# A change to a kernel

A Trainium2 kernel in raw Bass. Each change is traced through the code before it is run; then its result is given, and at the end why.

## The inputs

From the reference program:

~~~python
D_MODEL = 1024
BATCH = 1
SEQ = 512
DEPTH = 2
N_MIXERS = 2
EPS = 1e-6
ATTN_HEADS = 16
ATTN_KV_HEADS = 4
ATTN_HEAD_DIM = D_MODEL // ATTN_HEADS
ATTN_GROUP = ATTN_HEADS // ATTN_KV_HEADS
WINDOW = 128
BLOCK = 128
ROPE_THETA = 500000.0
ROPE_DIM = ATTN_HEAD_DIM // 4
Q_W = ATTN_HEADS * ATTN_HEAD_DIM
KV_W = ATTN_KV_HEADS * ATTN_HEAD_DIM
MEM_LEN = 256
MEM_HEADS = 4
MEM_HEAD_DIM = 128
MEM_W = MEM_HEADS * MEM_HEAD_DIM
LRU_WIDTH = D_MODEL
LRU_BLOCKS = 8
LRU_BLOCK_DIM = LRU_WIDTH // LRU_BLOCKS
LRU_C = 8.0
CONV_WIDTH = 4
CONV_LEFT = (CONV_WIDTH - 1) // 2
ATTN_IN_W = Q_W + 2 * KV_W + MEM_W
LRU_IN_W = 2 * LRU_WIDTH + MEM_W
MIX_OUT_W = Q_W + MEM_W
D_FF = 4 * D_MODEL
NEG = -1e30
GRID_W = 64
WIN_H_MAX = 8
WIN_W = 16
COL_BLOCK = 16
COL_SLAB = 32
NA_HEADS = 8
NA_HEAD_DIM = 64
NA_WIDTH = NA_HEADS * NA_HEAD_DIM
GLA_HEADS = 4
GLA_DK = 64
GLA_DV = 128
GLA_QK_WIDTH = GLA_HEADS * GLA_DK
GLA_V_WIDTH = GLA_HEADS * GLA_DV
GLA_GATE_RANK = 16
GLA_TAU = 16.0
def setup_inputs(seed=0):
    out = dict(first_inputs(seed))
    for name, value in second_inputs(seed + 1).items():
        if name != "x":
            out[name + "_2"] = value
    return out
def setup_inputs(seed=0):
    import zlib
    import numpy as np
    out = dict(_drawn_inputs(seed))
    spreads = {}
    factors = {'mem_norm': 7.019,
     'attn_sinks': 8.0,
     'lru_ba': 36.867,
     'lru_bx': 8.0,
     'ffn1_norm_2': 4.528,
     'na_rpb_2': 3.245,
     'na_gain_2': 16.299,
     'gla_gain_2': 27.004,
     'ffn2_norm_2': 6.389,
     'b_gate_f_2': 2.939,
     'b_gate_b_2': 2.746}
    for name, (base, spread) in spreads.items():
        noise = np.random.default_rng([zlib.crc32(name.encode()), seed]).standard_normal(out[name].shape)
        drawn = base * np.exp(spread * noise) if base else spread * noise
        out[name] = __import__('jax').numpy.asarray(drawn.astype(out[name].dtype))
    for name, factor in factors.items():
        out[name] = (out[name] * factor).astype(out[name].dtype)
    return out
~~~

## The kernel

This version passes the check below. Parts that the changes do not touch are left out, as marked.

~~~python
import math
import numpy as np
import concourse.bass as bass
from concourse import mybir
F32 = mybir.dt.float32
F32R = mybir.dt.float32r
I32 = mybir.dt.int32
U8 = mybir.dt.uint8
ALU = mybir.AluOpType
ACT = mybir.ActivationFunctionType
AX_X = mybir.AxisListType.X
P = 128
D = 1024
DT = D // P
S = 512
SB = S // P
# ... lines 17 to 25 left out
CB = 16
# ... lines 27 to 29 left out
GLA_HEADS, GLA_DK, GLA_DV = 4, 64, 128
GLA_TAU = 16.0
NEG = -1e30
SLAB_T = 16
# ... lines 34 to 48 left out
    def __init__(self, name, kind, slabs, tiles, blocks, layer=None, group=None, norm=None, next_norm=None, src=None,
                 alpha=None, last=False, ntile=None):
        self.name, self.kind, self.slabs, self.tiles, self.blocks = name, kind, slabs, tiles, blocks
        self.ktiles = tiles // blocks
        self.layer, self.group, self.src, self.alpha, self.ntile = layer, group, src, alpha, ntile
        self.norm = norm
        self.next_norm = next_norm
        self.last = last
def plan():
# ... lines 58 to 64 left out
        ph.append(Phase(f"in1_{l}", "proj", ntile // 2, 16, 2, norm=norm, layer=l, ntile=ntile))
# ... lines 66 to 74 left out
    for l in range(DEPTH):
        for f in range(2):
# ... lines 77 to 81 left out
            if f == 0:
                ph.append(Phase(f"in2_{l}", "proj", 12, 16, 2, norm=norm, layer=2 + l, ntile=24))
                ph.append(Phase(f"out2_{l}", "resid", 4, 16, 2, src="mix", alpha=1.0, last=True, next_norm=norm + 1,
                                layer=2 + l))
                norm += 1
    at = dict(slab=0, hid=0, swi=0)
    for p in ph:
        p.at = dict(at)
        at["slab"] += p.slabs
        if p.kind == "relu2":
            at["hid"] += p.slabs * p.blocks
        if p.kind == "swiglu":
            at["hid"] += p.slabs
            at["swi"] += p.slabs
# ... lines 96 to 100 left out
MID = 4
def gained(n):
    return n - (n > MID)
STEPS = [256, 128] + LEVELS
NSTEP = len(STEPS)
# ... lines 106 to 112 stand in the diff
    if H == 128:
        return [((2 * d + m) * P, (2 * m + d) * P, (2 * m + 1 - d) * P, P) for d in range(2) for m in range(2)]
    return [(m * 256, (m + 2 * d) * P, (2 - 2 * d) * P, 256) for m in range(2)]
def program(nc, a, out):
    def sem(name):
        return nc.alloc_semaphore(name)
    base = 16512
    KB = 1024
# ... lines 121 to 127 left out
    w_hi = at("w_hi", [2, SLAB_T * P], F32R, o_spl)
    w_lo = at("w_lo", [2, SLAB_T * P], F32R, o_spl + 16 * KB)
# ... lines 130 to 137 left out
    proj = at("proj", [24, S], F32, o_big)
# ... lines 139 to 146 left out
    mixG_hi = at("mixG_hi", [4, S], F32R, o_big + 64 * KB)
    mixG_lo = at("mixG_lo", [4, S], F32R, o_big + 72 * KB)
# ... lines 149 to 174 left out
    vtok_g = at("vtok_g", [SB, GLA_HEADS * GLA_DV], F32, o_big + 32 * KB)
    gy = at("gy", [2, 2, S], F32, o_big + 48 * KB)
    gl = at("gl", [2, 2, S], F32, o_big + 56 * KB)
    gfin = at("gfin", [2, 2, S], F32, o_big)
# ... lines 179 to 195 left out
    ones = const("ones", [P])
# ... lines 197 to 200 left out
    tmp = const("tmp", [2, S])
# ... lines 202 to 215 left out
    eps_c = const("eps_c", [1])
# ... lines 217 to 220 left out
    def v(name, i=0, n=1):
        return vec[:, VEC[name] + i:VEC[name] + i + n]
    mem_rms = tmp[:, 0, 0:MEM]
    ps = nc.alloc_psum_tensor("ps", [P, 8, BANK], F32)
# ... lines 225 to 232 left out
    mm_done = sem("mm_done")
# ... lines 234 to 258 left out
    esink_done = sem("esink_done")
# ... lines 260 to 263 left out
    rec_done = sem("rec_done")
# ... lines 265 to 298 left out
    fac_ready = sem("fac_ready")
    a_psum = sem("a_psum")
    a_read = sem("a_read")
    go_psum = sem("go_psum")
    gsq_done = sem("gsq_done")
# ... lines 304 to 309 stand in the diff
    cv0 = sem("cv0")
    xch = sem("xch")
    xc_ready = sem("xc_ready")
    g_mm = sem("g_mm")
    te_done = sem("te_done")
# ... lines 315 to 332 left out
    g_step = sem("g_step")
    gy_ready = sem("gy_ready")
    out_st = sem("out_st")
    Q = 4
    EV0 = 2 * Q
    def wait_all_dense(eng, slab):
        eng.wait_ge(evac, EV0 + Q * slab)
    class Unit:
        pass
    def window_units():
        us = []
# ... lines 344 to 363 left out
    def memory_units(l):
        us = []
# ... lines 366 to 380 left out
    def near_units(l):
        us = []
# ... lines 383 to 405 left out
    SECTIONS = {"window": window_units(), "mem0": memory_units(0), "mem1": memory_units(1),
                "near0": near_units(0), "near1": near_units(1)}
    un = fin = 0
    for name, us in SECTIONS.items():
# ... lines 410 to 457 left out
    def _(pool):
# ... lines 459 to 463 left out
        def squares(n, wait):
            if n:
                pool.wait_ge(ss_mm, n)
            wait(0)
            pool.tensor_tensor(ssq[:], x[:, 0, :], x[:, 0, :], ALU.mult).then_inc(ssq_ready, 1)
            with pool.Fori(1, DT) as m:
                wait(m)
                pool.wait_ge(ssq_ready, m + DT * n)
                pool.wait_ge(const_in, 16)
                pool.tensor_tensor(sq[:], tile(m), tile(m), ALU.mult).then_inc(sq_done, 1)
                pool.wait_ge(sq_done, m + (DT - 1) * n)
                pool.tensor_tensor(ssq[:], ssq[:], sq[:], ALU.add).then_inc(ssq_ready, 1)
# ... lines 476 to 493 left out
        def near(p, l):
            us = SECTIONS[f"near{l}"]
            wait_all_dense(pool, p.at["slab"] + p.slabs)
# ... lines 497 to 506 left out
            for j in range(NCB):
                off = NA_OFF[j] + 16
                var = {0: 0, -16: 2}.get(NA_OFF[j], 1)
                if j >= 2:
                    pool.wait_ge(s_read, us[2 * j - 3].n + 1)
# ... lines 512 to 532 left out
        def exponents(l):
            pool.wait_ge(gs_done, l + 1)
            pool.wait_ge(o_psum, SECTIONS[f"near{l}"][-1].n + 1)
            for s, H in enumerate(STEPS):
# ... lines 537 to 539 left out
                for part in range(2):
                    for f in range(2):
                        to = dec[:, s % 2, part, f, :].rearrange("p (n u h) -> p n u h", u=2, h=H)
                        for u in range(2):
                            d = 1 - (part + u) % 2
                            sums = gsum[:, d, f, :]
                            half = sums.rearrange("p (n u h) -> p n u h", u=2, h=H)[:, :, u, :]
                            m = H - 1 + d
                            mid = sums.rearrange("p (n h) -> p n h", h=2 * H)[:, :, m:m + 1].to_broadcast([P, nb, H])
                            last = pool.tensor_tensor(to[:, :, u, :], (half, mid)[1 - u], (mid, half)[1 - u],
                                                      ALU.subtract)
                last.then_inc(diff_done, 1)
        for p in PHASES:
            if p.kind == "gates":
                gelu_arguments(p)
            if p.kind == "proj" and p.layer >= 2:
                near(p, p.layer - 2)
                exponents(p.layer - 2)
            if p.name == "up2_0_0_0":
                squares(MID + 1, lambda m: pool.wait_ge(x_new, m + 1))
            if p.name in ("up2_0_0_0", "up2_1_0_0"):
                load_tables(p, int(p.name[4]))
            if p.kind == "resid" and p.last:
                e = Q // p.blocks
                squares(p.next_norm, lambda m: pool.wait_ge(evac, e * m + (EV0 + Q * p.at["slab"] + e)))
    TERMS = ((0, 0), (0, 1), (1, 0))
    @blk.tensor
    def _(pe):
        def token_rms(n):
            pe.wait_ge(ssq_ready, DT * (n + 1))
# ... lines 570 to 595 stand in the diff
            wait_all_dense(pe, p.at["slab"] - 1)
            for q in range(2):
                pe.wait_ge(lo_done, p.at["slab"] + q + 1)
                for m in range(2):
                    for k in range(4):
                        for n, (wp, xp) in enumerate(TERMS):
                            kk = 4 * q + k
                            last = pe.matmul(ps[:, 4 + m, :], (mem_hi, mem_lo)[xp][:, kk, m * P:(m + 1) * P],
                                             (w_hi, w_lo)[wp][:, q, k * BANK:(k + 1) * BANK],
                                             start=(kk == 0 and n == 0), stop=(kk == 7 and n == 2))
                last.then_inc(mm_done, Q)
        def attention(us):
            def scores(u):
                if u is not us[0]:
                    pe.wait_ge(s_read, u.n)
                for i in range(4):
                    o = score_ps(u, i)
                    if u.kind == "near":
                        o = o.rearrange("p (r c) -> p r c", c=SLAB_C)
                    last = pe.matmul(o, u.q[i], u.k[i], start=True, stop=True)
                last.then_inc(s_ready, 1)
            def turn_probs(u):
                pe.wait_ge(exp_done, u.n + 1)
                if u is not us[0]:
# ... lines 620 to 625 left out
            def weigh(u):
                pe.wait_ge(pt_ready, u.n + 1)
                if u is not us[0]:
# ... lines 629 to 634 left out
            def turn_out(u):
                if u.kind == "near":
                    pe.wait_ge(on_ready, u.nf + 1)
                else:
                    pe.wait_ge(o_ready, u.n + 1)
                if u.f > us[0].f:
                    pe.wait_ge(ot_ready, u.f)
                for t in range(u.ntile):
# ... lines 643 to 653 stand in the diff
            turn_out(us[-1])
            pe.wait_ge(ot_ready, us[-1].f + 1)
        def turn_values(groups, n0):
            for n, group in enumerate(groups):
                if n >= 2:
                    pe.wait_ge(vt_ready, n0 + n - 1)
                for t, src in enumerate(group):
                    last = pe.transpose(ps[:, 4 + n % 2, t * P:(t + 1) * P], src, ident[:])
                last.then_inc(vt_psum, 1)
            pe.wait_ge(vt_ready, n0 + len(groups))
        def window_prep():
            pe.wait_ge(win_in, 48)
            for t in range(10):
                if t >= 2:
                    pe.wait_ge(rope_t, t - 1)
                pe.matmul(ps[:, t % 2, :], rope_swap[:], proj[:, t, :], start=True, stop=True).then_inc(rope_mm, 1)
            turn_values([[proj[:, 10 + i % 2, (2 * n + i // 2) * P:(2 * n + i // 2 + 1) * P] for i in range(4)]
                         for n in range(2)], NVT["window"])
            pe.wait_ge(rope_done, 10)
        def lru_gates(p):
            for n in range(DT):
# ... lines 675 to 677 left out
                pe.wait_ge(evac, EV0 + Q * p.at["slab"] + n)
# ... lines 679 to 683 left out
                last.then_inc(mm_done, 1)
# ... lines 685 to 691 left out
        def gla_prep(l):
# ... lines 693 to 700 left out
            for b in range(SB):
                for h in range(4):
                    last = pe.transpose(ps[:, b, h * P:(h + 1) * P], proj[:, 16 + h, b * P:(b + 1) * P], ident[:])
            last.then_inc(vt_psum, 1)
        def gla(l):
            pe.wait_ge(gprep, l + 1)
            for hd in range(GLA_HEADS):
                f, lo = hd // 2, GLA_DK * (hd % 2)
                for b in range(SB):
                    last = pe.matmul(ps[:, hd, b * P:(b + 1) * P], proj[lo:lo + GLA_DK, 14 + f, b * P:(b + 1) * P],
                                     proj[lo:lo + GLA_DK, 12 + f, b * P:(b + 1) * P], start=True, stop=True)
            last.then_inc(a_psum, 1)
            for j, (s, d) in enumerate(PRODUCTS):
# ... lines 714 to 718 left out
                for hd in range(GLA_HEADS):
                    lo = GLA_DK * (hd % 2)
                    queries, keys = (fac[lo:lo + GLA_DK, s % 2, part, hd // 2, :] for part in range(2))
                    for c0, s0, t0, w in level_products(STEPS[s], d):
                        last = pe.matmul(ps[:, 4 * (j % 2) + hd, c0:c0 + w], keys[:, s0:s0 + P],
# ... lines 724 to 741 stand in the diff
            last = pe.matmul(ps[:, 7, 0:MEM], ones[:], mem_sq[:, k, :], start=(k == 0), stop=(k == DT - 1))
        last.then_inc(mem_ss, 1)
        pe.wait_ge(const_in, 48)
        for p in PHASES:
            s1 = p.at["slab"] + p.slabs
            if p.kind == "memk":
                product(p, lambda k: (mem_hi[:, k, :], mem_lo[:, k, :]), mem_ready, 0, MEM)
            elif p.kind == "memv":
                memory_values(p)
            elif p.kind == "proj":
                if p.layer == 0:
                    pe.wait_ge(mem_rt, 1)
                product(p, lambda k: (xg_hi[:, k, :], xg_lo[:, k, :]), xg_ready, DT * gained(p.norm), rms=p.norm)
                if p.layer >= 2:
                    codes(p.layer - 2)
                wait_all_dense(pe, s1)
                if p.layer == 0:
                    window_prep()
                    attention(SECTIONS["window"])
                    attention(SECTIONS["mem0"])
                elif p.layer == 1:
                    pe.wait_ge(ss_rt, p.norm + 1)
                    attention(SECTIONS["mem1"])
                else:
                    l = p.layer - 2
# ... lines 767 to 774 left out
            elif p.kind == "resid" and p.src == "mix":
                if p.layer == 0:
                    src = lambda k: (mixA_hi[:, k, :], mixA_lo[:, k, :])
                elif p.layer == 1:
                    pe.wait_ge(y_ready, DT)
# ... lines 780 to 789 stand in the diff
                if p.name == "up2_0_0_0":
                    token_rms(MID)
                product(p, lambda k: (xg_hi[:, k, :], xg_lo[:, k, :]), xg_ready, DT * gained(p.norm),
                        rms=p.norm if p.group == 0 else None)
        token_rms(NORMS - 1)
    @blk.scalar
    def _(act):
        def split_high(s, q, w, i=0, stride=0):
            act.wait_ge(slab_in[q], 16 * (s // 2 + 1) + 8 * stride * i)
            if not (isinstance(i, int) and s < 2):
                act.wait_ge(mm_done, Q * (s - 1) + Q * stride * i)
            act.activation(w_hi[:, q, 0:w], w_raw[:, q, 0:w], ACT.Copy).then_inc(hi_done, 1)
        def pick(t, j):
            return t[:, bass.ds(j, 1), :].rearrange("p a s -> p (a s)")
        def each_slab(p, epilogue):
            s0, n2 = p.at["slab"], p.slabs // 2
# ... lines 806 to 811 left out
            if p.next_tiles:
                with act.Fori(0, n2) as i:
# ... lines 814 to 818 left out
        def epilogue(p):
            s0 = p.at["slab"]
            def relu2(i, q):
                for b in range(2):
# ... lines 823 to 825 left out
                    act.activation(pick(hid_hi, j), tmp[:, b, :], ACT.Copy).then_inc(hid_h, 1)
            def swiglu(i, q):
                j = 2 * i + q
                act.wait_ge(evac, 2 * Q * i + (EV0 + Q * (s0 + q) + 2))
                act.activation(tmp[:, 0, :], tmp[:, 0, :], ACT.Silu).then_inc(silu_done, 1)
                act.wait_ge(hval, j + (p.at["hid"] + 1))
                act.wait_ge(const_in, 48)
                act.activation(pick(hid_hi, j), tmp[:, 1, :], ACT.Copy).then_inc(hid_h, 1)
            def resid(i, q):
                if not p.last or p.next_norm in (MID, NORMS - 1):
                    return
                for b in range(p.blocks):
                    m = 2 * p.blocks * i + (p.blocks * q + b)
                    act.wait_ge(evac, 2 * Q * i + (EV0 + Q * (s0 + q) + Q // p.blocks * (b + 1)))
                    act.wait_ge(const_in, 48)
                    g = vec[:, bass.ds(m + (VEC["norm"] + DT * p.next_norm), 1)]
                    act.activation(pick(xg_hi, m), pick(x, m), ACT.Copy, scale=g).then_inc(xg_h, 1)
            return {"relu2": relu2, "swiglu": swiglu, "resid": resid}.get(p.kind, lambda i, q: None)
        def rms(n):
# ... lines 845 to 853 stand in the diff
                last.then_inc(exp_done, 1)
# ... lines 855 to 860 stand in the diff
                act.activation(turned(u), ps[:, 4:4 + u.nk, :], ACT.Copy).then_inc(pt_ready, 1)
                if u.kind == "near" and u.last:
                    act.wait_ge(o_ready, u.n + 1)
                    if u.nf:
                        act.wait_ge(nvar_done, u.nf)
                    act.activation(sq[:], tmp[:, u.f % 2, :], ACT.Square, accum_out=nss[:]).then_inc(nss_done, 1)
        def values(dsts, n0):
            for n, dst in enumerate(dsts):
                act.wait_ge(vt_psum, n0 + n + 1)
                act.activation(dst, ps[:, 4 + n % 2, :], ACT.Copy).then_inc(vt_ready, 1)
        def lru(p, w):
            lam = lam_s
            def first_tap(n):
                if n >= 3:
                    act.wait_ge(y_done, n - 2)
                act.activation(xc[:, n % 3, :], proj[:, n, :], ACT.Identity, bias=v("conv_b", n),
                               scale=v("conv_w", 4 * n + 1)).then_inc(cv0, 1)
            def high(n):
                act.wait_ge(conv_done, n + 1)
                if n >= 2:
                    act.wait_ge(mm_done, Q * p.at["slab"] + n - 1)
                act.activation(xc_hi[:, n % 2, :], xc[:, n % 3, :], ACT.Copy).then_inc(xch, 1)
            def gates(n):
# ... lines 884 to 886 left out
                act.wait_ge(mm_done, Q * p.at["slab"] + n + 1)
# ... lines 888 to 891 left out
                act.wait_ge(evac, EV0 + Q * p.at["slab"] + n + 1)
# ... lines 893 to 905 left out
            def root(n):
                act.wait_ge(sqrt_in, n + 1)
                act.activation(l_w[:], l_w[:], ACT.Sqrt).then_inc(sqrt_done, 1)
# ... lines 909 to 915 left out
            for n in range(DT):
# ... lines 917 to 920 left out
                if n + 2 < DT:
                    high(n + 2)
                act.wait_ge(y_done, n + 1)
                act.activation(mixL_hi[:, n, :], l_y[:, n % 2, :], ACT.Copy).then_inc(y_hi, 1)
                if n + 1 < DT:
                    root(n + 1)
                if n % 4 == 3:
                    split_high(p.at["slab"] + n // 4 + 2, n // 4, w)
        def gla_prep(p, l):
# ... lines 930 to 934 left out
            act.activation(gl[:], gl[:], ACT.Ln, bias=1.0).then_inc(gl_done, 1)
            wait_all_dense(act, p.at["slab"] + p.slabs)
            act.wait_ge(vt_psum, NVT[f"gla{l}"] + 1)
            act.activation(vtok_g[:], ps[:, 0:4, :], ACT.Copy).then_inc(vt_ready, 1)
            act.activation(proj[:, 20:24, :], proj[:, 20:24, :], ACT.Silu)
            act.activation(proj[:, 12:14, :], proj[:, 12:14, :], ACT.Copy, scale=GLA_DK ** -0.5).then_inc(gprep, 1)
        def gla(l):
# ... lines 942 to 960 stand in the diff
        act.activation(mem_rms, ps[:, 7, 0:MEM], ACT.Sqrt, bias=eps_c[:], scale=1.0 / D).then_inc(mem_rt, 1)
        for s in range(2):
            split_high(s, s, SLAB_T * P)
        for k in range(DT):
            act.wait_ge(mem_g, k + 1)
            act.activation(mem_hi[:, k, :], mem_raw[:, k, :], ACT.Copy).then_inc(mem_h, 1)
        act.wait_ge(x_in, 16)
        for m in range(DT):
            act.activation(xg_hi[:, m, :], x[:, m, :], ACT.Copy, scale=v("norm", m)).then_inc(xg_h, 1)
# ... lines 970 to 974 left out
        for n, p in enumerate(PHASES):
            if p.name == "up2_0_0_0":
                rms(MID)
                for m in range(DT):
                    act.wait_ge(x_new, m + 1)
                    act.activation(xg_hi[:, m, :], x[:, m, :], ACT.Copy, scale=v("norm", DT * (MID + 1) + m))\
                        .then_inc(xg_h, 1)
            if p.kind == "proj" or (p.kind in ("relu2", "swiglu") and p.group == 0):
                rms(p.norm)
# ... lines 984 to 1000 left out
            if p.kind == "swiglu" and p.group == 0 and p.name in ("up2_0_0_0", "up2_1_0_0"):
                act.wait_ge(cw_in, 16 * (int(p.name[4]) + 1))
                act.activation(codew_hi[:], codew_raw[:], ACT.Copy).then_inc(cw_hi_done, 1)
        rms(NORMS - 1)
    @blk.vector
    def _(dve):
# ... lines 1007 to 1029 left out
        def epilogue(p):
            s0 = p.at["slab"]
            def block_done(i, q, b):
                dve.wait_ge(mm_done, 2 * Q * i + (Q * (s0 + q) + Q // p.blocks * (b + 1)))
            def read(i, q, b):
                dve.wait_ge(evac, 2 * Q * i + (EV0 + Q * (s0 + q) + Q // p.blocks * (b + 1)))
            def memk(i, q):
                for b in range(2):
                    block_done(i, q, b)
                    dve.tensor_copy(mk[:, p.layer, 2 * q + b, :], ps[:, 2 * q + b, 0:MEM]).then_inc(evac, Q // 2)
            def memv(i, q):
                if q == 1:
                    block_done(i, q, 0)
                    for m in range(2):
                        dve.tensor_copy(mv[:, p.layer, m, :], ps[:, 4 + m, :]).then_inc(evac, Q)
            def scaled(i, q):
                for b in range(2):
                    j = 4 * i + (2 * q + b)
                    block_done(i, q, b)
                    if p.layer >= 2 and isinstance(i, int) and i == 0:
                        shape = dict(j=NCB, c=CB)
                        dve.tensor_tensor(proj[:, j, :].rearrange("p (j r c) -> p r j c", r=ROWS, **shape),
                                          ps[:, 2 * q + b, :].rearrange("p (r j c) -> p r j c", **shape),
                                          r_bc[:].rearrange("p (r j c) -> p r j c", **shape), ALU.mult)\
                            .then_inc(evac, Q // 2)
                    else:
                        dve.tensor_tensor(pick(proj, j), ps[:, 2 * q + b, :], r_bc[:], ALU.mult)\
                            .then_inc(evac, Q // 2)
            def buffers_free(i, q):
                dve.wait_ge(lo_done, 2 * i + (s0 + q + 2))
            def relu2(i, q):
                buffers_free(i, q)
                for b in range(2):
                    block_done(i, q, b)
                    dve.tensor_tensor(tmp[:, b, :], ps[:, 2 * q + b, :], r_bc[:], ALU.mult).then_inc(evac, Q // 2)
# ... lines 1065 to 1073 left out
            def swiglu(i, q):
                j = 2 * i + q
                buffers_free(i, q)
                for b in range(2):
                    block_done(i, q, b)
                    dve.tensor_tensor(tmp[:, b, :], ps[:, 2 * q + b, :], r_bc[:], ALU.mult).then_inc(evac, Q // 2)
                read(i, q, 1)
                dve.wait_ge(silu_done, j + (p.at["swi"] + 1))
                dve.tensor_tensor(tmp[:, 1, :], tmp[:, 0, :], tmp[:, 1, :], ALU.mult).then_inc(hval, 1)
# ... lines 1083 to 1085 left out
            def resid(i, q):
                for b in range(p.blocks):
                    m = 2 * p.blocks * i + (p.blocks * q + b)
                    block_done(i, q, b)
                    dve.scalar_tensor_tensor(out=pick(x, m), in0=ps[:, 2 * q + b, :], scalar=p.alpha, in1=pick(x, m),
                                             op0=ALU.mult, op1=ALU.add).then_inc(evac, Q // p.blocks)
                if not p.last or p.next_norm in (MID, NORMS - 1):
                    return
                for b in range(p.blocks):
# ... lines 1095 to 1097 left out
                    dve.scalar_tensor_tensor(out=pick(xg_lo, m), in0=pick(x, m), scalar=g,
                                             in1=pick(xg_hi, m).bitcast(F32), op0=ALU.mult, op1=ALU.subtract)\
                        .then_inc(xg_ready, 1)
            return {"memk": memk, "memv": memv, "proj": scaled, "relu2": relu2, "swiglu": swiglu,
                    "resid": resid}[p.kind]
        def rms(n):
# ... lines 1104 to 1106 left out
        def attention(us):
            def front(u, n):
                dve.wait_ge(s_ready, u.n + 1)
                if n >= 2:
                    dve.wait_ge(pt_psum, u.n - 1)
                s_ = score_sb(u)
                if u.kind == "near":
                    dve.wait_ge(bias_ready, u.nf + 1)
                if u.mask is not None:
                    dve.scalar_tensor_tensor(out=s_, in0=score_ps(u), scalar=u.scale, in1=u.mask, op0=ALU.mult,
                                             op1=ALU.add).then_inc(s_read, 1)
                else:
                    dve.tensor_scalar(s_, score_ps(u), u.scale, None, ALU.mult).then_inc(s_read, 1)
                dve.wait_ge(s_read, u.n + 1)
                dve.tensor_reduce(mx[:], s_, AX_X, ALU.max).then_inc(mx_done, 1)
# ... lines 1122 to 1127 stand in the diff
                                             op1=ALU.min).then_inc(nm_ready, 1)
                    dve.wait_ge(nm_ready, u.n + 1)
                    dve.tensor_tensor(smx[:, u.n % 2, :], nmx[:, u.n % 2, :], sinks, ALU.subtract)\
                        .then_inc(sm_ready, 1)
                else:
                    dve.tensor_scalar(nmx[:, u.n % 2, :], mx[:], -1.0, None, ALU.mult).then_inc(nm_ready, 1)
            def back(u):
                dve.wait_ge(exp_done, u.n + 1)
                if u.kind == "window":
                    dve.wait_ge(esink_done, u.n + 1)
# ... lines 1138 to 1140 left out
                    dve.reciprocal(rec[:], den[:]).then_inc(rec_done, 1)
                else:
                    dve.reciprocal(rec[:], rowsum[:, u.n % 2, :]).then_inc(rec_done, 1)
                dve.wait_ge(rec_done, u.n + 1)
# ... lines 1145 to 1148 left out
                if u.kind == "near" and u.last:
# ... lines 1150 to 1154 left out
                    dve.tensor_scalar(tmp[:, u.f % 2, :], tmp[:, u.f % 2, :], npow[:], None, ALU.mult)\
                        .then_inc(on_ready, 1)
            def finish(u):
                dve.wait_ge(ot_psum, u.f + 1)
                src = ps[:, u.ot_bank, u.ot_col:u.ot_col + u.ntile * P]
                if u.kind == "near":
                    parts = [(src[:, t * P:(t + 1) * P].rearrange("p (r c) -> p r c", c=CB), u.hi[t], u.lo[t],
                              v("na_gain", 4 * (u.nf // NCB) + t)) for t in range(4)]
                    for s_, hi, lo, g in parts:
# ... lines 1164 to 1166 left out
                    for s_, hi, lo, g in parts:
                        last = dve.scalar_tensor_tensor(out=lo, in0=s_, scalar=g, in1=hi.bitcast(F32), op0=ALU.mult,
                                                        op1=ALU.subtract)
                    last.then_inc(ot_ready, 1)
                else:
                    s_ = src.rearrange("p (t q) -> p t q", t=u.ntile)
# ... lines 1173 to 1182 stand in the diff
            finish(us[-1])
        def rope_tables():
            def link(ins, n=[0]):
                n[0] += 1
                ins.then_inc(rope_step, 1)
                dve.wait_ge(rope_step, n[0])
# ... lines 1189 to 1193 left out
            link(dve.tensor_copy(rope_ang[:], rope_pos[:]))
            link(dve.tensor_scalar(rope_ang[:], rope_ang[:], v("inv_freq"), None, ALU.mult))
            for n, shift in enumerate((0.0, 0.25)):
                r = rope_r[:, n, :]
                link(dve.tensor_scalar(rope_k[:], rope_ang[:], 1 / two_pi, shift, ALU.mult, ALU.add))
                link(dve.tensor_scalar(rope_k[:], rope_k[:], big, None, ALU.add))
                link(dve.tensor_scalar(rope_k[:], rope_k[:], -big, None, ALU.add))
                link(dve.scalar_tensor_tensor(out=r, in0=rope_k[:], scalar=-c1, in1=rope_ang[:], op0=ALU.mult,
                                              op1=ALU.add))
                for cc in (c2, c3):
                    link(dve.scalar_tensor_tensor(out=r, in0=rope_k[:], scalar=-cc, in1=r, op0=ALU.mult, op1=ALU.add))
                if n:
                    link(dve.tensor_scalar(r, r, math.pi / 2, None, ALU.add))
                dve.tensor_scalar(r, r, 3.1415925, -3.1415925, ALU.min, ALU.max).then_inc(rope_arg, 1)
        def window_prep():
            dve.wait_ge(rope_sc, 1)
            for t in range(10):
                dve.wait_ge(rope_mm, t + 1)
                dve.tensor_tensor(tmp[:, t % 2, :], ps[:, t % 2, :], rope_sin[:], ALU.mult).then_inc(rope_t, 1)
                dve.tensor_tensor(proj[:, t, :], proj[:, t, :], rope_cos[:], ALU.mult).then_inc(rope_u, 1)
                dve.wait_ge(rope_t, t + 1)
                dve.wait_ge(rope_u, t + 1)
                dve.tensor_tensor(proj[:, t, :], proj[:, t, :], tmp[:, t % 2, :], ALU.add).then_inc(rope_done, 1)
        def lam_tables():
            n = [0]
            def link(ins):
                n[0] += 1
                ins.then_inc(lam_st, 1)
                dve.wait_ge(lam_st, n[0])
# ... lines 1223 to 1238 left out
        def lru(p, w):
            n_ = [0]
            def link(ins):
                n_[0] += 1
                ins.then_inc(lr_v, 1)
                dve.wait_ge(lr_v, n_[0])
            def conv(n):
# ... lines 1246 to 1249 left out
                for tap, to, frm in taps:
                    ins = dve.scalar_tensor_tensor(out=xc[:, n % 3, to], in0=x0[:, frm],
# ... lines 1252 to 1257 left out
            def low(n):
                dve.wait_ge(xch, n + 1)
                if n >= 2:
                    dve.wait_ge(mm_done, Q * p.at["slab"] + n - 1)
                dve.tensor_tensor(xc_lo[:, n % 2, :], xc[:, n % 3, :], xc_hi[:, n % 2, :].bitcast(F32), ALU.subtract)\
                    .then_inc(xc_ready, 1)
            def decays(n):
                vv, ee = l_v[:, n % 2], l_e[:, n % 2]
                dve.wait_ge(evac, EV0 + Q * p.at["slab"] + n + 1)
                for d in range(2):
                    ins = dve.scalar_tensor_tensor(out=vv[:, d, :], in0=vv[:, d, :], scalar=1.0, in1=xc[:, n % 3, :],
# ... lines 1269 to 1308 left out
        def gla_prep(l):
# ... lines 1310 to 1318 left out
            dve.wait_ge(g_step, GLINK * l + 1)
            dve.wait_ge(ga_done, 2 * l + 1)
            dve.tensor_scalar(gy[:], gy[:], 0.0, None, ALU.min).then_inc(g_step, 1)
            dve.wait_ge(g_step, GLINK * l + 2)
# ... lines 1323 to 1329 left out
        def gla(l):
            link_n = [GLINK * l + 2]
            def link(ins):
                link_n[0] += 1
                ins.then_inc(g_step, 1)
                dve.wait_ge(g_step, link_n[0])
# ... lines 1336 to 1341 left out
            def place(j):
                s, d = PRODUCTS[j]
                dve.wait_ge(a_psum, NPROD * l + j + 1)
                src = ps[:, 4 * (j % 2):4 * (j % 2) + 4, :]
                if j == 0:
                    last = dve.tensor_copy(att[:, :, 0:16:5, :], src.rearrange("p h (b t) -> p h b t", b=SB))
                elif d is not None:
                    i0 = 2 if d == 0 else 8
                    for hd in range(GLA_HEADS):
                        last = dve.tensor_copy(att[:, hd, i0:i0 + 8, :].rearrange("p (m k) t -> p m k t", m=2)
                                               [:, :, 0:2, :],
                                               src[:, hd, :].rearrange("p (m k t) -> p m k t", m=2, k=2))
                elif STEPS[s] == 128:
                    for i0, c0 in ((1, 0), (4, 256)):
                        last = dve.tensor_copy(att[:, :, i0:i0 + 11:10, :],
                                               src[:, :, c0:c0 + 256].rearrange("p h (m t) -> p h m t", m=2))
                else:
                    m = gla_mask[:, LEVELS.index(STEPS[s]), :].unsqueeze(1).to_broadcast([P, SB, P])
                    for hd in range(GLA_HEADS):
                        last = dve.copy_predicated(att[:, hd, 0:16:5, :], m,
                                                   src[:, hd, :].rearrange("p (b t) -> p b t", b=SB))
# ... lines 1363 to 1367 left out
            made = 0
            for j in range(1, NPROD):
                s = PRODUCTS[j][0]
                if made < min(s + 1, NSTEP - 1):
# ... lines 1372 to 1389 stand in the diff
        dve.wait_ge(const_in, 48)
        dve.tensor_scalar(nsink[:], v("sinks", 0, WIN_HEADS), -1.0, None, ALU.mult).then_inc(hb_done, 1)
        for g, (name, d) in enumerate((("ba", 0), ("bx", 0), ("ba", 1), ("bx", 1))):
            dve.tensor_scalar(hb[:].rearrange("p (n g) -> p n g", g=4)[:, :, g:g + 1], v(name, DT * d, DT).unsqueeze(2),
# ... lines 1394 to 1405 left out
        for k in range(DT):
            dve.wait_ge(mem_h, k + 1)
            dve.tensor_tensor(mem_lo[:, k, :], mem_raw[:, k, :], mem_hi[:, k, :].bitcast(F32), ALU.subtract)\
# ... lines 1409 to 1466 left out
def layout(i):
# ... lines 1468 to 1488 left out
    put("gla_gain", feature_tiles(f["gla_gain_2"]))
# ... lines 1490 to 1540 left out
    for l in range(DEPTH):
# ... lines 1542 to 1545 left out
        for n in range(2):
# ... lines 1547 to 1549 left out
            for h, nj in enumerate((12, 10)):
                order = [o for j in range(j0, j0 + nj) for o in (j, 22 + j)]
# ... lines 1552 to 1568 left out
~~~

## The check

Each version is built for the chip and then run in the instruction-level simulator with its race detector on. The run must end, and the outputs must be finite and agree with the reference within bounds. A version can fail by a data race, a semaphore race, a deadlock, NaN or inf, wrong values, a read of memory that it has not written, or a refusal by the build. The simulator fills memory that was never written with NaN and refuses most reads of bytes that still belong to an earlier tile.

## Change 1, to the kernel above

~~~diff
--- before.py
+++ after.py
@@ -106,7 +106,7 @@
 PRODUCTS = [(None, None), (0, 0), (0, 1)] + [(s, None) for s in range(1, NSTEP)]
 NPROD = len(PRODUCTS)
 LAST_OF = [max(j for j, (t, _) in enumerate(PRODUCTS) if t == s) for s in range(NSTEP)]
-GLINK = 14
+GLINK = 10
 def level_products(H, d):
     if H <= 64:
         return [(b * P, b * P, b * P, P) for b in range(SB)]
@@ -304,6 +304,7 @@
     gss_psum = sem("gss_psum")
     grt_done = sem("grt_done")
     gr_done = sem("gr_done")
+    gy_hi = sem("gy_hi")
     gyn_done = sem("gyn_done")
     lam_s1 = sem("lam_s1")
     lam_e = sem("lam_e")
@@ -570,26 +571,33 @@
             if n:
                 pe.wait_ge(ss_rt, n)
             pe.matmul(ps[:, 7, :], ones[:], ssq[:], start=True, stop=True).then_inc(ss_mm, 1)
-        def product(p, src, ready=None, base_ready=0, n=S, rms=None):
+        def product(p, src, ready=None, base_ready=0, n=S, rms=None, late=None):
             s0 = p.at["slab"]
             def slab(i, q):
                 pe.wait_ge(lo_done, 2 * i + (s0 + q + 1))
                 pe.wait_ge(evac, 2 * Q * i + (EV0 + Q * (s0 + q - 1)))
-                for b in range(p.blocks):
-                    for k in range(p.ktiles):
-                        if ready is not None:
-                            pe.wait_ge(ready, base_ready + k + 1)
-                        parts = src(k)
-                        t = (b * p.ktiles + k) * P
-                        for m, (wp, xp) in enumerate(TERMS):
-                            last = pe.matmul(ps[:, 2 * q + b, 0:n], (w_hi, w_lo)[wp][:, q, t:t + P], parts[xp],
-                                             start=(k == 0 and m == 0), stop=(k == p.ktiles - 1 and m == 2))
-                    last.then_inc(mm_done, Q // p.blocks)
-            if rms is not None:
+                order = [(b, k) for b in range(p.blocks) for k in range(p.ktiles)]
+                if late is not None and isinstance(i, int):
+                    order.sort(key=lambda bk: bk[1] >= 4)
+                for b, k in order:
+                    if ready is not None:
+                        pe.wait_ge(ready, base_ready + k + 1)
+                    if late is not None and k >= 4:
+                        pe.wait_ge(gy_ready, late + k - 3)
+                    parts = src(k)
+                    t = (b * p.ktiles + k) * P
+                    for m, (wp, xp) in enumerate(TERMS):
+                        last = pe.matmul(ps[:, 2 * q + b, 0:n], (w_hi, w_lo)[wp][:, q, t:t + P], parts[xp],
+                                         start=(k == 0 and m == 0), stop=(k == p.ktiles - 1 and m == 2))
+                    if k == p.ktiles - 1:
+                        last.then_inc(mm_done, Q // p.blocks)
+            peeled = rms is not None or late is not None
+            if peeled:
                 slab(0, 0)
-                token_rms(rms)
+                if rms is not None:
+                    token_rms(rms)
                 slab(0, 1)
-            with pe.Fori(0 if rms is None else 1, p.slabs // 2) as i:
+            with pe.Fori(1 if peeled else 0, p.slabs // 2) as i:
                 slab(i, 0)
                 slab(i, 1)
         def memory_values(p):
@@ -643,11 +651,12 @@
                     last = pe.transpose(ps[:, u.ot_bank, u.ot_col + t * P:u.ot_col + (t + 1) * P],
                                         tmp[:, u.f % 2, t * P:(t + 1) * P], ident[:])
                 last.then_inc(ot_psum, 1)
-            scores(us[0])
+            for u in us[:2]:
+                scores(u)
             for n, u in enumerate(us):
-                if n + 1 < len(us):
-                    scores(us[n + 1])
                 turn_probs(u)
+                if n + 2 < len(us):
+                    scores(us[n + 2])
                 if n and us[n - 1].last:
                     turn_out(us[n - 1])
                 weigh(u)
@@ -724,18 +733,21 @@
                                          queries[:, t0:t0 + w], start=True, stop=True)
                 last.then_inc(a_psum, 1)
             pe.wait_ge(a_read, NPROD * (l + 1))
+            def sums(hd):
+                pe.wait_ge(gsq_done, 4 * l + hd + 1)
+                if hd >= 2:
+                    pe.wait_ge(grt_done, 4 * l + hd - 1)
+                pe.matmul(ps[:, 2 + hd % 2, :], ones[:], tmp[:, hd % 2, :], start=True, stop=True)\
+                    .then_inc(gss_psum, 1)
             for hd in range(GLA_HEADS):
                 for s in range(SB):
-                    last = pe.matmul(ps[:, hd, :], vtok_g[:, s, hd * P:(hd + 1) * P],
+                    last = pe.matmul(ps[:, 4 + hd, :], vtok_g[:, s, hd * P:(hd + 1) * P],
                                      att[:, hd, s * SB:(s + 1) * SB, :].rearrange("p b t -> p (b t)"),
                                      start=(s == 0), stop=(s == SB - 1))
                 last.then_inc(go_psum, 1)
-            for hd in range(GLA_HEADS):
-                pe.wait_ge(gsq_done, 4 * l + hd + 1)
-                if hd >= 2:
-                    pe.wait_ge(grt_done, 4 * l + hd - 1)
-                pe.matmul(ps[:, 4 + hd % 2, :], ones[:], tmp[:, hd % 2, :], start=True, stop=True)\
-                    .then_inc(gss_psum, 1)
+                if hd:
+                    sums(hd - 1)
+            sums(GLA_HEADS - 1)
         pe.wait_ge(setup, 2)
         pe.wait_ge(mem_sq_done, 1)
         for k in range(DT):
@@ -780,10 +792,9 @@
                     src = lambda k: ((mixL_hi[:, k, :], mixL_lo[:, k, :]) if k < DT else
                                      (mixM_hi[:, k - DT, :], mixM_lo[:, k - DT, :]))
                 else:
-                    pe.wait_ge(gy_ready, GLA_HEADS * (p.layer - 1))
                     src = lambda k: ((mixN_hi[:, k, :], mixN_lo[:, k, :]) if k < 4 else
                                      (mixG_hi[:, k - 4, :], mixG_lo[:, k - 4, :]))
-                product(p, src)
+                product(p, src, late=GLA_HEADS * (p.layer - 2) if p.layer >= 2 else None)
             elif p.kind == "resid":
                 product(p, lambda k: (hid_hi[:, k, :], hid_lo[:, k, :]), hid_ready, p.at["hid"] - p.ktiles)
             else:
@@ -845,9 +856,11 @@
             act.wait_ge(ss_mm, n + 1)
             act.activation(r_bc[:], ps[:, 7, :], ACT.Sqrt, bias=eps_c[:], scale=1.0 / D).then_inc(ss_rt, 1)
         def attention(us):
-            for n, u in enumerate(us):
+            def exponentials(u, n):
                 s_ = score_sb(u)
                 act.wait_ge(nm_ready, u.n + 1)
+                if n >= 2:
+                    act.wait_ge(rec_done, u.n - 1)
                 for i in range(4):
                     last = act.activation(s_[:, i, :], s_[:, i, :], ACT.Exp, bias=nmx[:, u.n % 2, i:i + 1],
                                           accum_out=rowsum[:, u.n % 2, i:i + 1])
@@ -855,6 +868,10 @@
                 if u.kind == "window":
                     act.wait_ge(sm_ready, u.n + 1)
                     act.activation(esink[:, u.n % 2, :], smx[:, u.n % 2, :], ACT.Exp).then_inc(esink_done, 1)
+            exponentials(us[0], 0)
+            for n, u in enumerate(us):
+                if n + 1 < len(us):
+                    exponentials(us[n + 1], n + 1)
                 act.wait_ge(pt_psum, u.n + 1)
                 if n >= 2:
                     act.wait_ge(o_psum, u.n - 1)
@@ -942,19 +959,34 @@
             for s in range(NSTEP):
                 act.wait_ge(diff_done, NSTEP * l + s + 1)
                 act.activation(dec[:, s % 2], dec[:, s % 2], ACT.Exp, scale=1.0 / GLA_TAU).then_inc(dec_done, 1)
-            for hd in range(GLA_HEADS):
+            def squares(hd):
                 n = 4 * l + hd
                 act.wait_ge(go_psum, n + 1)
                 if hd >= 2:
                     act.wait_ge(gss_psum, n - 1)
-                act.activation(tmp[:, hd % 2, :], ps[:, hd, :], ACT.Square).then_inc(gsq_done, 1)
-            for hd in range(GLA_HEADS):
+                act.activation(tmp[:, hd % 2, :], ps[:, 4 + hd, :], ACT.Square).then_inc(gsq_done, 1)
+            def root(hd):
                 n = 4 * l + hd
                 act.wait_ge(gss_psum, n + 1)
                 if hd >= 2:
                     act.wait_ge(gyn_done, n - 1)
-                act.activation(gfin[:, 0, hd % 2, :], ps[:, 4 + hd % 2, :], ACT.Sqrt, bias=eps_c[:],
+                act.activation(gfin[:, 0, hd % 2, :], ps[:, 2 + hd % 2, :], ACT.Sqrt, bias=eps_c[:],
                                scale=1.0 / GLA_DV).then_inc(grt_done, 1)
+            def high(hd):
+                act.wait_ge(gyn_done, 4 * l + hd + 1)
+                act.activation(mixG_hi[:, hd, :], gfin[:, 1, hd % 2, :], ACT.Copy).then_inc(gy_hi, 1)
+            squares(0)
+            squares(1)
+            root(0)
+            squares(2)
+            root(1)
+            squares(3)
+            high(0)
+            root(2)
+            high(1)
+            root(3)
+            high(2)
+            high(3)
         act.wait_ge(setup, 2)
         act.wait_ge(const_in, 48)
         act.wait_ge(mem_ss, 1)
@@ -1122,6 +1154,8 @@
                 dve.wait_ge(mx_done, u.n + 1)
                 if n >= 2:
                     dve.wait_ge(exp_done, u.n - 1)
+                    if u.kind == "window":
+                        dve.wait_ge(esink_done, u.n - 1)
                 if u.kind == "window":
                     sinks = nsink[:, u.sink:u.sink + 4]
                     dve.scalar_tensor_tensor(out=nmx[:, u.n % 2, :], in0=mx[:], scalar=-1.0, in1=sinks, op0=ALU.mult,
@@ -1173,10 +1207,11 @@
                     dve.tensor_copy(u.hi[0], s_).then_inc(ot_hi, 1)
                     dve.wait_ge(ot_hi, u.f + 1)
                     dve.tensor_tensor(u.lo[0], s_, u.hi[0].bitcast(F32), ALU.subtract).then_inc(ot_ready, 1)
-            front(us[0], 0)
+            for n, u in enumerate(us[:2]):
+                front(u, n)
             for n, u in enumerate(us):
-                if n + 1 < len(us):
-                    front(us[n + 1], n + 1)
+                if n + 2 < len(us):
+                    front(us[n + 2], n + 2)
                 back(u)
                 if n and us[n - 1].last:
                     finish(us[n - 1])
@@ -1372,18 +1407,24 @@
                     made += 1
                     factors(made)
                 place(j)
+            def low(hd):
+                dve.wait_ge(gy_hi, 4 * l + hd + 1)
+                dve.tensor_tensor(mixG_lo[:, hd, :], gfin[:, 1, hd % 2, :], mixG_hi[:, hd, :].bitcast(F32),
+                                  ALU.subtract).then_inc(gy_ready, 1)
+                dve.wait_ge(gy_ready, 4 * l + hd + 1)
             for hd in range(GLA_HEADS):
                 n = 4 * l + hd
                 r, y = gfin[:, 0, hd % 2, :], gfin[:, 1, hd % 2, :]
+                dve.wait_ge(gsq_done, n + 1)
+                link(dve.scalar_tensor_tensor(out=y, in0=ps[:, 4 + hd, :], scalar=v("gla_gain", l),
+                                              in1=proj[:, 20 + hd, :], op0=ALU.mult, op1=ALU.mult))
                 dve.wait_ge(grt_done, n + 1)
                 link(dve.reciprocal(r, r))
-                dve.scalar_tensor_tensor(out=y, in0=ps[:, hd, :], scalar=v("gla_gain", l), in1=r, op0=ALU.mult,
-                                         op1=ALU.mult).then_inc(gyn_done, 1)
+                dve.tensor_tensor(y, y, r, ALU.mult).then_inc(gyn_done, 1)
                 dve.wait_ge(gyn_done, n + 1)
-                link(dve.tensor_tensor(y, y, proj[:, 20 + hd, :], ALU.mult))
-                link(dve.tensor_copy(mixG_hi[:, hd, :], y))
-                dve.tensor_tensor(mixG_lo[:, hd, :], y, mixG_hi[:, hd, :].bitcast(F32), ALU.subtract)\
-                    .then_inc(gy_ready, 1)
+                if hd:
+                    low(hd - 1)
+            low(GLA_HEADS - 1)
         dve.memset(ones[:], 1.0).then_inc(setup, 1)
         dve.memset(eps_c[:], EPS).then_inc(setup, 1)
         dve.memset(mx[:], 0.0).then_inc(evac, EV0)
~~~

### Trace

1. The hunks in order.
   - `GLINK` goes from 14 to 10 (semaphore `g_step`).
   - A semaphore `gy_hi` is added.
   - `product` gains `late`: slabs 0 and 1 are peeled, (b, k) is reordered, and `gy_ready` is waited on per k.
   - PE attention issues scores two units ahead.
   - PE `gla` puts outputs in banks 4..7 and sums in banks 2 and 3, interleaved.
   - The out2 call drops its whole wait on `gy_ready` and passes `late`.
   - ACT attention runs the exponentials one unit ahead, with a `rec_done` wait.
   - ACT `gla` uses `squares`/`root`/`high`; `mixG_hi` is now written by ACT.
   - DVE `front` gets an `esink_done` wait and runs two ahead.
   - The DVE `gla` tail multiplies gain and gate first, then the reciprocal, and delays `low`.

2. `GLINK`. `gla` starts at `link_n = [GLINK * l + 2]`. The old tail had three links per head, 12 in all, and 2+12=14, so the left-out part contains none. The new tail links the product and the reciprocal: 8, and 2+8=10. For l=1 the start is 12, ten from layer 0 plus two. The count closes.

3. `product` with `late`. out2 has 16 tiles and 2 blocks, so `ktiles`=8. The stable sort gives (0,0..3), (1,0..3), (0,4..7), (1,4..7). Does interleaving open two groups in one bank? Block b writes `ps[:, 2 * q + b`, so banks 0 and 1 for q=0. The Trainium skill's PSUM page makes the `first_mm` clear cover only its own bank, so neither group loses bits. `start` is at k=0, `stop` at k=7, and `mm_done` rises by 2 after (0,7) and by 2 after (1,7), as the epilogue expects. The loop then runs i=1 only, since there are 4 slabs.

4. `gy_ready`. For l=0, `late`=0: k=4 waits for 1 and k=7 for 4. For l=1, `late`=4: 5 to 8. Both halves of mixG head k-4 are covered, because `low` increments only after waiting on `gy_hi`. mixN (k<4) was finished before `gla`: near attention ends on `ot_ready`, and `exponents` itself waits on near's last `o_psum`.

5. Can slab(0,0) meet gla's tail in PSUM? It writes banks 0 and 1; the tail uses 2..7. Slab(0,1) writes 2 and 3, but follows slab(0,0)'s k=7 wait for the fourth `gy_ready`, behind root(3). Closed.

6. PE `gla` banks. `pe.wait_ge(a_read, NPROD * (l + 1))` frees all eight banks from `place`. go(hd) fills bank 4+hd. sums(2) reuses bank 2 after `grt_done` 4l+1, which is root(0); sums(3) reuses bank 3 after root(1). ACT reads bank 4+hd for the square, and DVE reads it only after `gsq_done` n+1, so ACT and DVE never share the bank at once. `tmp` slot 0 is rewritten by squares(2) after `gss_psum` 4l+1, which is sums(0).

7. Tail cycle check for l=0.
   - PE: go0, go1, sums0 (gsq 1), go2, sums1 (gsq 2), go3, sums2 (gsq 3, grt 1), sums3 (gsq 4, grt 2).
   - ACT: sq0, sq1, root0 (gss 1), sq2 (go 3, gss 1), root1 (gss 2), sq3 (go 4, gss 2), high0 (gyn 1), root2 (gss 3, gyn 1), high1 (gyn 2), root3 (gss 4, gyn 2), high2, high3.
   - DVE head 1 ends in low0, needing high0; head 2 needs root2, then low1 needs high1; head 3 needs root3.
   Each wait points to something issued earlier on an engine not blocked by the waiter. No cycle.

8. `gfin` reuse. y slot 0 is overwritten by head 2's first op. Its readers are high(0) and low(0); low(0) ran at the end of head 1 after `gy_hi` 1 and its own completion wait. Slot 1 likewise by low(1). r slot 0 is rewritten by root(2) after `gyn_done` 1, the last reader of r. y is written under a link before `y, y, r`, and the reciprocal is linked too. The value is o·gain·gate/r, the same product as before.

9. Earlier `gfin` writes. y(0) is now written while go2 and go3 may still read `att` and `vtok_g`. Does `gfin` overlap them? It covers o_big+0..8 KiB, proj tiles 0..3; `vtok_g` sits at +32 KiB. The address of `att` is left out. It holds 4·16·128·4 B = 32 KiB; starting at o_big it would cover proj 12..15, the q/k source tiles of GLA, as `place` proceeds with the factors. That makes an overlap unlikely, but no printed line proves it. `mixG_hi` is written only after squares(3), hence after all go matmuls. proj 20..23 were made by ACT before `gprep`, ahead of the `gsq_done` that DVE waits on.

10. Attention buffers, middle unit n. front(n+2) overwrites score slot n%2 after `pt_psum` ≥ n+1, so turn_probs(n) is done. `nmx` is guarded by `exp_done` ≥ n+1, and `smx` by the added `esink_done` ≥ n+1. back(n) still reads `rowsum` and `esink` after that; exponentials(n+2) overwrites them only after `rec_done` ≥ n+1. The reciprocal follows the denominator, so both are free. `mx` is single, but its reader precedes the next reduce on strict-FIFO VectorE, with the `s_read` and `s_ready` waits between.

11. Attention order. On ACT: exp(0), exp(1), copy(0), exp(2), copy(1). exp(2) needs front(2) and rec(0). front(2) needs scores(2), behind turn_probs(0), which needs exp(0). back(0)'s reciprocal needs only exp(0), and its later output needs weigh(0), fed by copy(0), which precedes exp(2). In general exp(n+1) needs front(n+1) and rec(n-1), both from DVE trip n-1, and, the near units' norm aside, that trip needs at most copy(n-1). turn_out(n-1) comes after scores(n+2), and finish(n-2) comes in DVE trip n-1. No cycle.

12. Near units. front(2j) needs the bias of frame j; the pool needs `s_read` of unit 2j-3, read earlier. ACT's norm square waits `o_ready` of back(n), which follows front(n+2); that needs turn_probs(n) and scores(n+2), already on PE ahead of weigh(n). `tmp` slots are freed by finish(f-2), still ahead of back for frame f.

13. Section edges and last trips. us[0] and us[1] skip waits, but DVE reached them after the previous section's backs, and PE after its last `ot_ready`. scores(us[1]) still waits `s_read`. The final trips drop the lookahead by the `< len(us)` tests. Score, turned and output banks are in left-out lines; scores stay single-buffered by `s_read`, and the pairing of a pending score with turn_out(n-1) is as in the old order, so no new bank overlap shows.

14. Weighing. No fault was found. The riskiest new access is head 2's y write into `gfin`, closed by low(0)'s `dve.wait_ge(gy_hi, 4 * l + hd + 1)`; next is exp(n+2) over `rowsum`, closed by `act.wait_ge(rec_done, u.n - 1)`. What remains is the unseen address of `att` and the PSUM column choices. The forecast is a pass.

Verdict before the run: it passes the check (chance of passing: 85 in 100).

### Result

The version passed the check.

## Why change 1 passed

A near version failed with a data race:

~~~text
PsumBankConflict: PSUM bank conflict (core 0): Activation READ(ps) and the earlier DVE READ(ps) both use PSUM bank 4, partitions 0-31, and nothing orders them: the earlier instruction is DVE instruction #1206 and engine Activation is only synchronized with DVE instructions through #1205.
[cut]
~~~

From that version to this one:

~~~diff
--- before.py
+++ after.py
@@ -581,15 +581,15 @@
                     order.sort(key=lambda bk: bk[1] >= 4)
                 for b, k in order:
-                        if ready is not None:
-                            pe.wait_ge(ready, base_ready + k + 1)
-                        if late is not None and k >= 4:
-                            pe.wait_ge(gy_ready, late + k - 3)
-                        parts = src(k)
-                        t = (b * p.ktiles + k) * P
-                        for m, (wp, xp) in enumerate(TERMS):
-                            last = pe.matmul(ps[:, 2 * q + b, 0:n], (w_hi, w_lo)[wp][:, q, t:t + P], parts[xp],
-                                             start=(k == 0 and m == 0), stop=(k == p.ktiles - 1 and m == 2))
-                        if k == p.ktiles - 1:
-                            last.then_inc(mm_done, Q // p.blocks)
+                    if ready is not None:
+                        pe.wait_ge(ready, base_ready + k + 1)
+                    if late is not None and k >= 4:
+                        pe.wait_ge(gy_ready, late + k - 3)
+                    parts = src(k)
+                    t = (b * p.ktiles + k) * P
+                    for m, (wp, xp) in enumerate(TERMS):
+                        last = pe.matmul(ps[:, 2 * q + b, 0:n], (w_hi, w_lo)[wp][:, q, t:t + P], parts[xp],
+                                         start=(k == 0 and m == 0), stop=(k == p.ktiles - 1 and m == 2))
+                    if k == p.ktiles - 1:
+                        last.then_inc(mm_done, Q // p.blocks)
             peeled = rms is not None or late is not None
             if peeled:
@@ -1416,5 +1416,5 @@
                 n = 4 * l + hd
                 r, y = gfin[:, 0, hd % 2, :], gfin[:, 1, hd % 2, :]
-                dve.wait_ge(go_psum, n + 1)
+                dve.wait_ge(gsq_done, n + 1)
                 link(dve.scalar_tensor_tensor(out=y, in0=ps[:, 4 + hd, :], scalar=v("gla_gain", l),
                                               in1=proj[:, 20 + hd, :], op0=ALU.mult, op1=ALU.mult))
~~~

The place most easily broken is the gla tail on DVE. The gain and gate product reads `ps[:, 4 + hd, :]`, and ACT's `squares(hd)` reads the same bank. DVE read the head's output bank before the change too, but only after `grt_done`; the product now comes ahead of that wait. `squares` starts after `go_psum` reaches n + 1. In the near version the DVE product waited on that same count, `dve.wait_ge(go_psum, n + 1)`, so both readers were ordered behind the matmul but not against each other.

Its message names an Activation READ and an earlier DVE READ of bank 4 with nothing ordering them. The wait is the only line of the near diff that differs in effect, so the pair is a `squares(hd)` and the product of the same head; bank 4 makes it head 0, since 4 + 0 = 4.

The passing version waits on `dve.wait_ge(gsq_done, n + 1)`. That increment is attached to the Square itself, so ACT has finished with bank 4 + hd before DVE reads it. The other hunk of the near diff only re-indents.

The deciding rule comes from the message and the Trainium skill's PSUM page: two engines on one bank and quadrant collide even when both only read. The sums and roots sit in banks 2 and 3, reused behind `grt_done`, and `gfin` reuse is closed by `low` and `gyn_done`.

The trace in hindsight. Step 6 decided it: it named the `gsq_done` wait as what keeps ACT and DVE out of one bank, which the near run confirms. The last step ranked other accesses as riskier.

Step 13 is false in "is as in the old order". Before, the latest score issued ahead of `turn_out(us[n - 1])` was that of unit n + 1; now it is that of unit n + 2.

Steps 9 and 13 rested on left-out lines: the address of `att`, and the score, turned and output banks. The pass settles for the simulator that no conflict or overlap is reported there, and that the order in steps 7 and 11 does not deadlock. It settles nothing about the chip.

To carry over. When a change moves a second engine's read of a PSUM bank ahead of the wait that used to precede it, check that its wait is on the other reader's completion, not merely on the matmul that filled the bank.
